# A change to a kernel

A Trainium2 kernel in raw Bass. Each change is traced through the code before it is run; then its result is given, and at the end why.

## The inputs

From the reference program:

~~~python
D_MODEL = 1024
BATCH = 1
SEQ = 512
DEPTH = 1
N_META = 16
EPS = 1e-6
ATT_HEADS = 8
ATT_HEAD_DIM = 64
ATT_WIDTH = ATT_HEADS * ATT_HEAD_DIM
Q_BLOCK = 128
HGRN_HEADS = 8
HGRN_K = 128
HGRN_V = 128
HGRN_KEY_WIDTH = HGRN_HEADS * HGRN_K
HGRN_WIDTH = HGRN_HEADS * HGRN_V
HGRN_CHUNK = 64
N_GROUPS = 4
EXPERTS_PER_GROUP = 8
N_EXPERTS = N_GROUPS * EXPERTS_PER_GROUP
TOP_K = 2
EXPERT_FF = 512
MOE_BLOCK = 128
IN_SIZES = (ATT_WIDTH, ATT_WIDTH, ATT_WIDTH, ATT_HEADS, HGRN_KEY_WIDTH, HGRN_KEY_WIDTH, HGRN_WIDTH, HGRN_WIDTH, D_MODEL, D_MODEL)
IN_WIDTH = sum(IN_SIZES)
D_FF = 2816
FOURIER_GROUPS = 8
FOURIER_GROUP_DIM = 64
D_FOURIER = FOURIER_GROUPS * FOURIER_GROUP_DIM
D_SCONV = 512
SCONV_WIDTH = 3
DN_HEADS = 4
DN_HEAD_DIM = 128
D_DN = DN_HEADS * DN_HEAD_DIM
DN_CONV_WIDTH = 3
CHUNK = 64
N_BRANCH = 3
PROJ_SIZES = (D_FOURIER, 3 * D_SCONV, 3 * D_DN, D_DN, 2 * DN_HEADS, 2 * DN_HEADS, N_BRANCH * D_MODEL)
_drawn_inputs = setup_inputs
def setup_inputs(seed=0):
    out = dict(first_inputs(seed))
    for name, value in second_inputs(seed + 1).items():
        if name != "x":
            out[name + "_2"] = value
    return out
def setup_inputs(seed=0):
    import zlib
    import numpy as np
    out = dict(_drawn_inputs(seed))
    spreads = {}
    factors = {'hgrn_norm_w': 3.416, 'b_router_group': 6.093, 'b_router_expert': 4.662, 'dn_norm_2': 3.91}
    for name, (base, spread) in spreads.items():
        noise = np.random.default_rng([zlib.crc32(name.encode()), seed]).standard_normal(out[name].shape)
        drawn = base * np.exp(spread * noise) if base else spread * noise
        out[name] = jnp.asarray(drawn.astype(out[name].dtype))
    for name, factor in factors.items():
        out[name] = (out[name] * factor).astype(out[name].dtype)
    return out
~~~

## The kernel

This version passes the check below. Parts that the changes do not touch are left out, as marked.

~~~python
from contextlib import ExitStack
import numpy as np
import concourse.bass as bass
from concourse import mybir
F32 = mybir.dt.float32
F32R = mybir.dt.float32r
I32 = mybir.dt.int32
U32 = mybir.dt.uint32
ALU = mybir.AluOpType
ACT = mybir.ActivationFunctionType
AX = mybir.AxisListType.X
MUL, ADD, SUB, MAX = ALU.mult, ALU.add, ALU.subtract, ALU.max
D, NM, S, L = 1024, 16, 512, 528
HF = 264
FF, NE, EFF = 2816, 32, 512
# ... lines 16 to 33 left out
    at, n = {}, 0
    for name, w in widths.items():
        at[name] = n
# ... lines 37 to 85 left out
    def next(self):
        self.n += 1
        return self.sem
# ... lines 89 to 91 left out
    def at(self, n):
        return self.sem, self.base + n
    def last(self):
        return self.sem, self.base + self.n
# ... lines 96 to 110 left out
    def dve(self, name):
        return self.take("dve", name)
# ... lines 113 to 125 left out
class K:
    def __init__(self, nc, a, out):
        self.nc, self.a, self.out = nc, a, out
        self.P, self.V, self.A, self.G, self.SP = nc.tensor, nc.vector, nc.scalar, nc.gpsimd, nc.sync
        self.sig = Signals(nc)
        self.ps = nc.alloc_psum_tensor("ps", [128, 8, 512], F32).ap()
# ... lines 132 to 145 left out
        self.uT, self.ul = self.both("uT", [128, 8, L])
        self.sq, self.rb = sb("sq", [128, 2, L]), sb("rb", [128, L])
        self.fin, self.eps2 = sb("fing", [128, 2, 8]), sb("eps2", [128, 1])
        self.ones, self.eps, self.warm = sb("o1", [128, 128]), sb("eps", [128, 1]), sb("warm", [128, 1])
# ... lines 150 to 153 left out
        at = -(-self.nc.sbuf_base // 32) * 32
        x = st.enter_context(self.nc.sbuf_tensor(name, shape, F32)).ap() if st else self.sb(name, shape)
        return x, self.nc.alloc_sbuf_tensor_at(name + "r", shape, F32R, offset=at).ap()
    def at(self, name, shape, offset, dt=F32):
        return self.nc.alloc_sbuf_tensor_at(name, shape, dt, offset=offset).ap()
    def high(self, st, name):
        self.uh = st.enter_context(self.nc.sbuf_tensor(name, [128, 8, L], F32R)).ap()
    def mm(self, out, lhsT, rhs, start, stop):
        return self.P.matmul(out, lhsT, rhs, start=start, stop=stop, skip_group_check=True)
# ... lines 163 to 179 left out
    def pair(self, n=3):
# ... lines 181 to 207 left out
    def chunk(self, i):
# ... lines 209 to 220 left out
def split(r0, r1):
# ... lines 222 to 263 left out
        sig = k.sig
# ... lines 265 to 312 left out
        k.A.activation(rb, rb, ACT.Exp, scale=-0.5).then_inc(self.root.next(), 1)
# ... lines 314 to 318 left out
        k.V.scalar_tensor_tensor(out=out[:, m, self.r0:L], in0=x[:, m, self.r0:L], scalar=w[m],
                                 in1=k.rb[:, 0:self.n], op0=MUL, op1=MUL).then_inc(self.scaled.next(), 1)
# ... lines 321 to 330 left out
        sig = k.sig
# ... lines 332 to 342 left out
        k.V.scalar_tensor_tensor(out=self.lo[:, m, c], in0=k.hT[:, m, c], scalar=self.gains[m],
                                 in1=self.hi[:, m, c].bitcast(F32), op0=MUL, op1=SUB).then_inc(self.parts.low.next(), 1)
# ... lines 345 to 372 left out
        k.A.activation(rb, rb, ACT.Exp, scale=-0.5).then_inc(self.root.next(), 1)
class Split:
    def __init__(self, k, name):
        self.k, self.place, self.size, self.before = k, [], [], {}
        self.cast, self.rest, self.used = k.sig.act("cast" + name), k.sig.dve("rest" + name), k.sig.pe("used" + name)
# ... lines 378 to 393 left out
    def rest_dve(self, i):
        if i < len(self.place):
            self.k.V.wait_ge(*self.cast.at(i + 1))
            high, low = self.halves(i)
# ... lines 398 to 403 left out
        self.before[i] = j
# ... lines 405 to 413 left out
        self.k, self.high, self.low = k, k.sig.act("high" + name), k.sig.dve("low" + name)
# ... lines 415 to 418 left out
        V, h = self.k.V, h.bitcast(F32)
# ... lines 420 to 454 left out
    def dve(self, read, W):
        k = self.k
        W.rest_dve(0)
        W.rest_dve(1)
        for m in range(10):
            if m < 8:
                self.n.scale_dve(k.hT, [k.vec["mix"][:, i:i + 1] for i in range(8)], k.uT, m, k.ld_h[m // 2].last())
            if m >= 2:
                self.n.low_dve(self.parts, m - 2, read.at(m - 1))
# ... lines 464 to 472 left out
        self.prob, self.probT = sb("P", [128, 3, L]), sb("PT", [128, 3, 5, 128])
        self.sm = sb("sm", [128, 3, 4])
        sig = k.sig
# ... lines 476 to 486 left out
        self.bank = {}
# ... lines 488 to 494 left out
        k, P = self.k, self.k.P
# ... lines 496 to 529 left out
        P = k.P
# ... lines 531 to 538 left out
        k, P = self.k, self.k.P
# ... lines 540 to 553 left out
        k, P = self.k, self.k.P
# ... lines 555 to 562 left out
        k, P = self.k, self.k.P
# ... lines 564 to 577 left out
        k, A = self.k, self.k.A
# ... lines 579 to 584 left out
        A.activation(f1, f1, ACT.Exp, scale=-1.0).then_inc(g.next(), 1)
        A.wait_ge(*g.last())
        A.activation(f1, f1, ACT.Ln, bias=1.0).then_inc(g.next(), 1)
# ... lines 588 to 611 left out
        k, A, i = self.k, self.k.A, p % 2
# ... lines 613 to 628 left out
        k, V = self.k, self.k.V
# ... lines 630 to 669 left out
        k, V, i = self.k, self.k.V, p % 2
# ... lines 671 to 687 left out
        sig = k.sig
        self.prod = sig.pe("bprod")
        self.sigm, self.mixed = sig.act("bsigm"), sig.dve("bmixed")
        self.part, self.chunk, self.bank = {}, {}, {}
# ... lines 692 to 695 left out
        self.chunk[m] = k.loads
        k.load(k.a["w_oa"][m, :, 1024:1536], 512, self.prod.at(m + 1))
    def pe(self, m, pair):
        k, P = self.k, self.k.P
# ... lines 700 to 719 left out
        k, A, i = self.k, self.k.A, self.part[m]
# ... lines 721 to 729 left out
    def dve(self, m):
        k, V = self.k, self.k.V
        self.W.ahead_dve(self.part[m])
        for _ in range(11):
            yield 1
        V.wait_ge(*self.sigm.at(m + 1))
        V.wait_ge(*self.prod.at(m + 1))
        if m == 0:
            V.wait_ge(*k.spilled.last())
        V.scalar_tensor_tensor(out=k.hT[:, m, NM:L], in0=self.gt[:, m % 2, :], scalar=1.0,
                               in1=k.ps[:, self.bank["prod", m], :], op0=ADD, op1=MUL).then_inc(self.mixed.next(), 1)
# ... lines 741 to 752 left out
class Hgrn:
# ... lines 754 to 764 left out
        sig = k.sig
# ... lines 766 to 779 left out
        self.bank = {}
# ... lines 781 to 786 left out
    def row(self):
# ... lines 788 to 814 left out
    def product_pe(self, n, h, r0, free):
        k, W = self.k, self.W
        wh, wl = W.halves_pe(self.part[n, h])
        self.bank[n, h] = b = self.pair()
        for t in range(8):
            for p, (w, x) in enumerate(((wh, k.uh), (wh, k.ul), (wl, k.uh))):
                for j, (c0, c1) in enumerate(split(r0, L)):
                    ins = k.mm(k.ps[:, b + j, 0:c1 - c0], w[t], x[:, t, c0:c1], t == 0 and p == 0, t == 7 and p == 2)
            if t < 7:
                yield 1
        ins.then_inc(W.used.next(), 1)
        k.give((b, b + 1), free.at(h + 1))
        yield 1
    def project_pe(self, h):
        k, P = self.k, self.k.P
# ... lines 830 to 841 left out
        k, P, i = self.k, self.k.P, h % 2
# ... lines 843 to 866 left out
    def output_pe(self, h, beat):
        k, P, i, i3 = self.k, self.k.P, h % 2, h % 3
# ... lines 869 to 887 left out
        if beat == 6:
            self.bank["sum", h] = b = self.row()
            P.wait_ge(*self.o_sq.at(h + 1))
            k.mm(k.ps[:, b, :], k.ones, k.sq[:, 0, 0:S], True, True).then_inc(self.sum.next(), 1)
            k.give((b,), self.o_log.at(h + 1))
    def act(self):
        A, lbv = self.k.A, self.lbv
# ... lines 895 to 921 left out
    def project_act(self, h):
        k, A, i, i3 = self.k, self.k.A, h % 2, h % 3
# ... lines 924 to 938 left out
        A.copy(two(self.vd), k.wide(self.bank["v", h])).then_inc(self.vd_out.next(), 1)
# ... lines 940 to 946 left out
        A.copy(self.vv[0:NM, i3, 0, :], k.ps[0:NM, b + 1, 0:128]).then_inc(self.v_out.next(), 1)
        yield 1
    def level_act(self, h, n):
        A, i = self.k.A, h % 2
# ... lines 951 to 962 left out
    def turn_act(self, h):
        k, A, i = self.k, self.k.A, h % 2
        A.wait_ge(*self.kturn.at(h + 1))
        A.copy(self.kdt[:, i, 1:5, :].rearrange("p a c -> p (a c)"), k.ps[:, 4, :])
        A.copy(self.kdt[0:NM, i, 0, :], k.ps[0:NM, 5, 0:128]).then_inc(self.kdt_out.next(), 1)
    def output_act(self, h, n):
        k, A, i = self.k, self.k.A, h % 2
# ... lines 970 to 982 left out
    def dve(self):
        k, V = self.k, self.k.V
        l0, l1 = k.vec["lb"][:, 0:8], k.vec["lb"][:, 8:16]
        m, x0, x1 = (self.lbv[:, j, :] for j in range(3))
        lb = self.lb
        V.tensor_tensor(m, l0, l1, MAX).then_inc(lb.next(), 1)
        V.wait_ge(*lb.last())
        V.tensor_tensor(x0, l0, m, SUB).then_inc(lb.next(), 1)
        V.tensor_tensor(x1, l1, m, SUB).then_inc(lb.next(), 1)
        V.wait_ge(*self.lbe.at(2))
        V.tensor_tensor(x1, x0, x1, ADD).then_inc(lb.next(), 1)
        V.wait_ge(*lb.last())
        V.reciprocal(x1, x1).then_inc(lb.next(), 1)
        V.wait_ge(*lb.last())
        V.tensor_tensor(x0, x0, x1, MUL).then_inc(lb.next(), 1)
        V.wait_ge(*lb.last())
        V.tensor_scalar(self.omv, x0, -1.0, 1.0, MUL, ADD).then_inc(lb.next(), 1)
        V.tensor_scalar(self.hn, k.vec["hn"], 0.5, None, MUL).then_inc(lb.next(), 1)
        fill = Fill()
        for h in range(10):
            fill.rest += ([self.project_dve(h)] if h < 8 else []) + [self.branch.dve(m) for m in BESIDE[h]]
            for n in range(8 if h else 0):
                if h == 9 and n in (4, 5):
                    self.ahead.rest_dve(n - 4)
                if h < 9:
                    self.level_dve(h - 1, n)
                fill(STEPS[h][0])
                if h >= 2:
                    self.output_dve(h - 2, n)
                fill(STEPS[h][1])
            fill(1000)
    def project_dve(self, h):
        k, V, W, i = self.k, self.k.V, self.W, h % 2
# ... lines 1016 to 1040 left out
    def level_dve(self, h, n):
        k, V, i = self.k, self.k.V, h % 2
        bb, kd = self.bb[:, i, :], self.kd[:, i, :]
        hs = 64 >> n
        if n < 7:
# ... lines 1046 to 1051 left out
            V.tensor_tensor(d3[:, :, 0:hs], ref, B[:, :, 0:hs], SUB).then_inc(self.d_sub.next(), 1)
            V.tensor_tensor(d3[:, :, hs:2 * hs], B[:, :, hs:2 * hs], ref, SUB).then_inc(self.d_sub.next(), 1)
        if n == 0:
            V.wait_ge(*self.E_out.at(h + 1))
            V.tensor_tensor(self.qe[:, i, :], self.q[:, i, :], self.E[:, i, NM:L], MUL).then_inc(self.qe_out.next(), 1)
            late = bb[:, NM:L].rearrange("p (c x) -> p c x", c=4)
            V.tensor_tensor(kd[:, NM:L].rearrange("p (c x) -> p c x", c=4),
                            late[:, :, 127:128].to_broadcast([128, 4, 128]), late, SUB).then_inc(self.kd_sub.next(), 1)
            V.tensor_tensor(kd[:, 0:NM], bb[:, NM - 1:NM].to_broadcast([128, NM]), bb[:, 0:NM], SUB).then_inc(
# ... lines 1061 to 1093 left out
        k, V, i, i3 = self.k, self.k.V, h % 2, h % 3
# ... lines 1095 to 1114 left out
class MixOut:
# ... lines 1116 to 1120 left out
        sig = k.sig
# ... lines 1122 to 1125 left out
        self.bank = {}
    def product_pe(self, i, xh, xl, r0, first, free):
        k = self.k
        w = self.W.halves_pe(i)
        self.bank[i] = b = k.pair()
        linear3(k, b, w, tiles(xh, 8), tiles(xl, 8), r0, r0 + S, first).then_inc(self.W.used.next(), 1)
        k.give((b, b + 1), free)
# ... lines 1133 to 1159 left out
        k, A, W = self.k, self.k.A, self.W
# ... lines 1161 to 1181 left out
    def dve(self):
        k, V, W = self.k, self.k.V, self.W
        for m in range(8):
            i = m % 2
            W.ahead_dve(2 * m)
            if m == 0:
                for x in range(8):
                    self.po.low_dve(self.oh[:, x, :], self.oH[:, x, :], self.oL[:, x, :], x)
            W.ahead_dve(2 * m + 1)
            V.wait_ge(*W.used.at(2 * m + 2))
            V.wait_ge(*self.sigm.at(m + 1))
            V.scalar_tensor_tensor(out=self.gt[:, i, :], in0=self.gt[:, i, :], scalar=1.0,
                                   in1=k.ps[:, self.bank[2 * m + 1], :], op0=ADD, op1=MUL).then_inc(
                self.gated.next(), 1)
            V.wait_ge(*self.gated.last())
            V.tensor_tensor(k.hT[:, m, NM:L], self.gt[:, i, :], k.hT[:, m, NM:L], ADD).then_inc(self.mixed.next(), 1)
        for m in range(8):
            self.pm.low_dve(k.hT[:, m, NM:L], k.uh[:, m, NM:L], k.ul[:, m, NM:L], m, W.used.at(16), scale=0.5)
        for m in range(8):
            W.ahead_dve(16 + m)
            V.wait_ge(*W.used.at(17 + m))
            if m == 0:
                V.wait_ge(*self.back.at(16))
            V.tensor_tensor(k.hT[:, m, NM:L], self.oh[:, m, :], k.ps[:, self.bank[16 + m], :], ADD).then_inc(
                self.h_out.next(), 1)
            if m >= 2:
                self.nrm.gather_dve(m - 1)
        self.nrm.gather_dve(7)
    def pool(self):
        k, G = self.k, self.k.G
        G.wait_ge(*self.po.low.at(8))
# ... lines 1213 to 1265 left out
class Route:
# ... lines 1267 to 1275 left out
        self.tokens, self.pair, self.gates = sb("rtok", [64, NOV]), sb("rpair", [128, NE // 2]), sb("rgates", [128, NBLK])
        self.row, self.rt = sb("rrow", [128, S]), sb("rroot", [128, 4])
# ... lines 1278 to 1287 left out
        sig = k.sig
# ... lines 1289 to 1297 left out
        self.rows = [sig.pdma(f"rows{i}") for i in range(4)]
        self.cleared = sig.pool("cleared")
        self.bank = {}
    def pe(self):
        k, P = self.k, self.k.P
# ... lines 1303 to 1348 left out
        A, ps, b = self.k.A, self.k.ps, self.bank["row", i]
# ... lines 1350 to 1353 left out
    def act(self):
        k, A = self.k, self.k.A
        self.norm.root_act()
        A.wait_ge(*self.tturn.at(1))
        A.copy(self.rt, k.ps[:, self.bank["lturn"] + 1, 0:4]).then_inc(self.rooted.next(), 1)
# ... lines 1359 to 1370 left out
    def pool(self):
        k, G = self.k, self.k.G
        G.dma_start(k.hT[:, :, 0:NM], k.a["m2T"]).then_inc(k.ld_m2.landing(), 16)
        for i in range(4):
            G.wait_ge(*self.rowed.at(2 * i + 2))
            G.dma_start(k.vrow[128 * i:128 * i + 128, :], self.sent[:, i, :]).then_inc(self.rows[i].landing(), 16)
        G.wait_ge(*self.rturn.at(4))
        G.memset(self.xg, 0.0).then_inc(self.cleared.next(), 1)
    def first_dve(self, out, eq, w):
        V, s, m = self.k.V, self.step, self.s[:, 3, 0:4]
# ... lines 1381 to 1385 left out
        V.tensor_tensor(out, eq, m.unsqueeze(2).to_broadcast(list(eq.shape)), ALU.is_equal).then_inc(s.next(), 1)
    def dve(self):
        k, V, mix, iota = self.k, self.k.V, self.mix, self.k.con["io"]
        for j in range(8):
            V.tensor_scalar(self.row[:, 64 * j:64 * j + 64], iota, 64.0 * j, None, ADD)
        V.tensor_scalar(self.io, iota, -1.0, 64.0, MUL, ADD).then_inc(self.step.next(), 1)
        V.wait_ge(*self.norm.root.at(1))
        for h, lgT in enumerate((self.lgT, self.lgT2)):
            V.wait_ge(*mix.logits.at(7 + h))
            p = slice(64 * h, 64 * h + 36)
            V.tensor_tensor(lgT, k.ps[p, mix.lg_bank, :], k.rb[p, 0:S], MUL).then_inc(self.lg_out.next(), 1)
        self.choose_dve()
        self.place_dve()
    def choose_dve(self):
        k, V, s = self.k, self.k.V, self.step
# ... lines 1401 to 1408 left out
        row = lambda x, n: x[:, 0:n].unsqueeze(1).to_broadcast([128, 4, n])
# ... lines 1410 to 1413 left out
        V.tensor_tensor(gd, gl, up(gm, 4), SUB).then_inc(self.gdiff.next(), 1)
        V.tensor_tensor(gx, gl, up(gm, 4), ALU.is_equal).then_inc(s.next(), 1)
# ... lines 1416 to 1429 left out
        V.tensor_tensor(e2, ee, up(v1, 32), ALU.is_equal).then_inc(s.next(), 1)
        self.first_dve(oh[:, 0], e2, row(down, 32))
        V.wait_ge(*s.last())
        V.scalar_tensor_tensor(out=ee, in0=oh[:, 0], scalar=-BIG, in1=ee, op0=MUL, op1=ADD).then_inc(s.next(), 1)
# ... lines 1434 to 1436 left out
        V.tensor_tensor(e2, ee, up(v2, 32), ALU.is_equal).then_inc(s.next(), 1)
        self.first_dve(oh[:, 1], e2, row(down, 32))
        V.tensor_tensor(v2, v2, v1, SUB).then_inc(self.vdiff.next(), 1)
# ... lines 1440 to 1455 left out
    def expert_dve(self):
        k, V, s = self.k, self.k.V, self.step
        prod = k.sq[:, 1, 0:256].rearrange("p (j e) -> p j e", j=8)
        V.tensor_tensor(prod, self.oh.rearrange("p k a e -> p (k a) e"),
                        k.con["io"][:, 0:32].unsqueeze(1).to_broadcast([128, 8, 32]), MUL).then_inc(s.next(), 1)
        V.wait_ge(*s.last())
        V.tensor_reduce(self.s[:, 7, :], prod, AX, ADD).then_inc(s.next(), 1)
    def place_dve(self):
        k, V, s = self.k, self.k.V, self.step
# ... lines 1465 to 1467 left out
        edge = self.row[:, 64:512:64]
        prod = k.sq[:, 0, 0:256].rearrange("p (k a e) -> p k a e", k=2, a=4)
# ... lines 1470 to 1476 left out
        V.tensor_tensor(prod, oh, k.ps[:, b, 0:128].rearrange("p (a e) -> p a e", a=4).unsqueeze(1).to_broadcast(
# ... lines 1478 to 1481 left out
        V.tensor_reduce(f(6), prod.rearrange("p k a e -> p (k a) e"), AX, ADD).then_inc(s.next(), 1)
        V.wait_ge(*s.last())
        V.tensor_tensor_scan(end, k.ones[:, 0:32], nob, 0.0, MUL, ADD).then_inc(s.next(), 1)
# ... lines 1485 to 1487 left out
        V.tensor_tensor(nob, end, nob, SUB).then_inc(s.next(), 1)
        V.tensor_reduce(f(9), past, AX, ADD).then_inc(s.next(), 1)
        V.wait_ge(*s.last())
        V.tensor_tensor(prod.rearrange("p k a e -> p (k a) e"), oh.rearrange("p k a e -> p (k a) e"),
                        nob.unsqueeze(1).to_broadcast([128, 8, 32]), MUL).then_inc(s.next(), 1)
        V.scalar_tensor_tensor(out=f(6), in0=f(9), scalar=-64.0, in1=f(6), op0=MUL, op1=ADD).then_inc(s.next(), 1)
        V.wait_ge(*s.last())
        V.tensor_reduce(f(8), prod.rearrange("p k a e -> p (k a) e"), AX, ADD).then_inc(s.next(), 1)
        V.tensor_tensor(self.R, iota.unsqueeze(1).to_broadcast([128, 8, 64]), f(6).unsqueeze(2).to_broadcast([128, 8, 64]),
                        ALU.is_equal)
# ... lines 1498 to 1500 left out
        V.scalar_tensor_tensor(out=f(11), in0=f(11), scalar=NE - 1.0, in1=f(7), op0=ADD, op1=SUB).then_inc(s.next(), 1)
        V.wait_ge(*s.last())
        V.scalar_tensor_tensor(out=f(10), in0=f(9), scalar=1.0, in1=f(11), op0=ALU.min, op1=MUL).then_inc(s.next(), 1)
# ... lines 1504 to 1506 left out
        V.tensor_tensor(here.rearrange("p k a n -> p (k a) n"), iota[:, 0:NBLK].unsqueeze(1).to_broadcast([128, 8, NBLK]),
                        f(10).unsqueeze(2).to_broadcast([128, 8, NBLK]), ALU.is_equal).then_inc(s.next(), 1)
# ... lines 1509 to 1516 left out
        V.tensor_scalar(self.idx, k.ps[:, b, 0:NE // 2], -1.0, float(S), MUL, ADD).then_inc(self.indexed.next(), 1)
        V.tensor_scalar(self.pair, k.ps[:, b, 0:NE // 2], -1.0, float(S), MUL, ADD).then_inc(self.given.next(), 1)
# ... lines 1519 to 1529 left out
        V.tensor_scalar(self.ov[:, 1:1 + NOV], self.ovf, NE - 1.0, None, ALU.min).then_inc(self.blocks.next(), 1)
        V.tensor_copy(self.ov[:, 0:1], end[0:1, 31:32]).then_inc(self.blocks.next(), 1)
class Experts:
    def __init__(self, k, st, route, more, free, nxt, ahead):
        self.nxt, self.ahead = nxt, ahead
        self.k, self.route, self.xg, self.idx = k, route, route.xg, route.idx
        sb = lambda name, shape, dt=F32: st.enter_context(k.nc.sbuf_tensor(name, shape, dt)).ap()
        self.more = more
        k.lend(*k.both("rmore", [128, more, SLOT], st), *free)
        self.xT, self.hT, self.ac = route.xT, route.hT, route.ac
        self.to = sb("eto", [128, 2, S], F32R)
        y, r = (x.rearrange("p a c -> p (a c)") for x in (k.uT, k.ul))
        part = lambda x, j: x[:, 1024 * j:1024 * j + 1024]
        self.yb, self.yl, self.yh = [part(y, j) for j in (0, 1)], [part(r, j) for j in (0, 1)], [part(r, j) for j in (2, 3)]
        self.chunk0 = k.loads
        sig = k.sig
        self.got = [sig.pdma(f"got{i}") for i in range(3)]
        self.xturn, self.hturn, self.into, self.outof = sig.pe("xturn"), sig.pe("hturn"), sig.pe("into"), sig.pe("outof")
# ... lines 1548 to 1554 stand in the diff
    def chunk_out(self, e):
        return self.chunk0 + (6 * e + 8 if e < NE - 1 else 6 * e + 4)
# ... lines 1557 to 1565 stand in the diff
            if e < NE:
                for c in range(4):
                    k.load(k.a["w_ein"][e, c], 2048, self.into.at(4 * e + c + 1))
            if e:
                for c in range(2):
                    k.load(k.a["w_eout"][e - 1, c], 2048, self.outof.at(2 * (e - 1) + c + 1))
        k.take_back(self.more)
    def pe(self):
        self.rows_pe(0)
# ... lines 1575 to 1599 stand in the diff
        k.mm(k.ps[:, b, :], self.yl[q % 2][:, c], self.to[:, q % 2, :], False, True).then_inc(self.comb.next(), 1)
        k.give((b,), self.added.at(n + 1))
    def rows_pe(self, e):
        k, b = self.k, self.bank("x", e)
        k.take(b)
        q, p = e // 2, slice(64 * (e % 2), 64 * (e % 2) + 64)
        k.P.wait_ge(*self.got[q % 3].at(16 * (q // 3 + 1)))
        for x in range(8):
# ... lines 1608 to 1614 stand in the diff
        for c in range(n):
            w = k.chunk(chunk + c)
            k.P.wait_ge(*k.there(chunk + c))
            for y in range(2):
                t = 2 * c + y
                for h in range(2):
# ... lines 1621 to 1628 stand in the diff
        k.take(b)
        k.P.wait_ge(*self.prod.at(e + 1))
        for x in range(4):
            ins = k.P.transpose(k.ps[:, b, 64 * x:64 * x + 64], self.ac[64:128, e % 2, 128 * x:128 * x + 128],
                                k.ident[64:128, 64:128])
        ins.then_inc(self.hturn.next(), 1)
        k.give((b,), self.h_out.at(e + 1))
    def act(self):
        k, A = self.k, self.k.A
        self.rows_act(0)
        for e in range(NE + 1):
            if e + 1 < NE:
# ... lines 1641 to 1643 left out
            if e < NE:
# ... lines 1645 to 1648 left out
                A.activation(self.ac[64:128, e % 2, :], k.ps[0:64, self.bank("in", e), :], ACT.Silu).then_inc(
                    self.silu.next(), 1)
            if e == NE:
                for i in range(3):
                    self.ahead.cast_act(i)
            if e:
                q, p = (e - 1) // 2, 64 * ((e - 1) % 2)
                A.wait_ge(*self.outof.at(2 * e))
                if q >= 2:
# ... lines 1658 to 1664 stand in the diff
    def rows_act(self, e):
        k, A = self.k, self.k.A
        A.wait_ge(*self.xturn.at(e + 1))
        if e >= 2:
            A.wait_ge(*self.into.at(4 * (e - 1)))
        A.copy(self.xT[:, e % 2].rearrange("p a c -> p (a c)"), k.ps[:, self.bank("x", e), :]).then_inc(
            self.x_out.next(), 1)
    def dve(self):
# ... lines 1673 to 1680 stand in the diff
                    V.wait_ge(*self.outof.at(2 * (e - 2)))
                V.tensor_copy(self.hT[:, (e - 1) % 2].rearrange("p a c -> p (a c)"),
                              k.ps[:, self.bank("h", e - 1), 0:256]).then_inc(self.h_out.next(), 1)
            if e < NE:
                h = self.ac[64:128, e % 2, :]
# ... lines 1686 to 1697 stand in the diff
                    self.y_dve.next(), 1)
                if p:
                    V.tensor_scalar(self.to[:, q % 2, :], self.route.row, pair[:, q:q + 1], None, ALU.is_equal).then_inc(
                        self.ones.next(), 1)
# ... lines 1702 to 1707 stand in the diff
        if n >= 8:
            k.V.wait_ge(*self.added.at(n - 7))
        k.V.tensor_tensor(h, h, k.ps[:, self.bank("to", n), :], ADD).then_inc(self.added.next(), 1)
    def first_pool(self):
        self.k.G.wait_ge(*self.route.cleared.at(1))
        self.k.G.wait_ge(*self.route.indexed.at(1))
        for q in range(3):
            self.gather_pool(q)
    def pool(self):
        k, G = self.k, self.k.G
        for q in range(3, NE // 2):
# ... lines 1719 to 1725 left out
class Overflow:
    def __init__(self, k, st, route):
        self.k, self.route, self.idx, self.ov = k, route, route.more, route.ov
# ... lines 1729 to 1731 left out
        self.hT, self.yb = sb("ovhT", [128, 4, 64]), sb("ovy", [64, D])
        self.tk, self.gt, self.to = sb("ovt", [64, 1]), sb("ovg", [64, 1]), sb("ovto", [64, S])
        sem = lambda n: Sig(k.nc.alloc_semaphore("over_" + n), 0, n)
        self.turned, self.into, self.outof = sem("turned"), sem("into"), sem("outof")
# ... lines 1736 to 1738 left out
    def run(self, count, *before):
        k, nc = self.k, self.k.nc
        with nc.If(count > 0):
# ... lines 1742 to 1744 left out
            with nc.Fori(0, NOV) as j:
                with nc.If(j < count):
                    e = k.SP.value_load(self.ov[0:1, bass.ds(j + 1, 1)], min_val=0, max_val=NE - 1)
# ... lines 1748 to 1756 left out
                    for s in (self.turned, self.into, self.outof, self.picked, self.moved, self.gated, self.summed,
# ... lines 1758 to 1775 left out
    def pe(self):
        k, P = self.k, self.k.P
# ... lines 1778 to 1794 left out
        for c in range(2):
# ... lines 1796 to 1800 left out
            ins.then_inc(self.outof.next(), 1)
        P.wait_ge(*self.summed.at(2))
        for m in range(8):
            ins = k.mm(k.ps[:, m, :], self.yb[:, 128 * m:128 * m + 128], self.to, True, True)
        ins.then_inc(self.spread.next(), 1)
    def act(self):
        k, A = self.k, self.k.A
        A.wait_ge(*self.into.at(4))
        A.activation(self.hb[:, 0, :], k.ps[0:64, 1, :], ACT.Silu).then_inc(self.silu.next(), 1)
    def dve(self, j):
        k, V = self.k, self.k.V
        V.memset(self.xg, 0.0).then_inc(self.picked.next(), 1)
        V.tensor_copy(self.ix, self.idx[:, bass.ds(j, 1)]).then_inc(self.picked.next(), 1)
        V.tensor_copy(self.tk, self.route.tokens[:, bass.ds(j, 1)]).then_inc(self.picked.next(), 1)
        V.tensor_copy(self.gt, self.route.gates[0:64, bass.ds(j + NE, 1)]).then_inc(self.picked.next(), 1)
        V.wait_ge(*self.turned.at(1))
        V.tensor_copy(self.xT.rearrange("p a c -> p (a c)"), k.ps[:, 0, :]).then_inc(self.moved.next(), 1)
        V.wait_ge(*self.silu.at(1))
        V.wait_ge(*self.picked.at(4))
        V.scalar_tensor_tensor(out=self.hb[:, 1, :], in0=self.hb[:, 0, :], scalar=self.gt, in1=k.ps[0:64, 2, :], op0=MUL,
                               op1=MUL).then_inc(self.gated.next(), 1)
        V.tensor_scalar(self.to, self.route.row[0:64], self.tk, None, ALU.is_equal).then_inc(self.moved.next(), 1)
        V.wait_ge(*self.turned.at(2))
        V.tensor_copy(self.hT.rearrange("p a c -> p (a c)"), k.ps[:, 3, 0:256]).then_inc(self.moved.next(), 1)
        V.wait_ge(*self.outof.at(2))
        for c in range(2):
            V.tensor_copy(self.yb[:, 512 * c:512 * c + 512], k.ps[0:64, 4 + c, :]).then_inc(self.summed.next(), 1)
        V.wait_ge(*self.spread.at(1))
        for m in range(8):
            h = k.hT[:, m, NM:L]
            ins = V.tensor_tensor(h, h, k.ps[:, m, :], ADD)
        ins.then_inc(self.summed.next(), 1)
class BlockEnd:
    def __init__(self, k):
        self.k, sig = k, k.sig
# ... lines 1836 to 1849 left out
        k, V, g, fin = self.k, self.k.V, self.k.vec["fin"], self.k.fin
# ... lines 1851 to 1856 left out
        k, V, x = self.k, self.k.V, self.k.hT[:, :, 0:NM]
# ... lines 1858 to 1869 left out
        k, A, rb = self.k, self.k.A, self.k.rb[:, 0:NM]
# ... lines 1871 to 1874 left out
        A.activation(rb, rb, ACT.Exp, scale=-0.5).then_inc(self.mroot.next(), 1)
    def act(self, added, W):
        k, A = self.k, self.k.A
        k.table(ACT.Ln)
        A.wait_ge(*self.small.at(6))
        A.copy(k.uh[:, :, 0:NM], self.um).then_inc(self.mhigh.next(), 1)
        for m in range(8):
            A.wait_ge(*added.at(4 * NE - 7 + m))
# ... lines 1883 to 1893 left out
    def dve(self, exp, W):
        k, V, um = self.k, self.k.V, self.um
        V.tensor_tensor(um, k.hT[:, :, 0:NM], k.vec["g"][:, 0:8].unsqueeze(2).to_broadcast([128, 8, NM]), MUL).then_inc(
            self.small.next(), 1)
        add = lambda m: exp.add_dve(4 * NE - 8 + m)
        V.wait_ge(*self.mhigh.at(1))
        V.tensor_tensor(self.lo[:, :, 0:NM], um, k.uh[:, :, 0:NM].bitcast(F32), SUB).then_inc(self.mlow.next(), 1)
        add(0)
        add(1)
        for m in range(6):
            add(m + 2)
            self.low_dve(m)
        self.low_dve(6)
        self.low_dve(7)
        W.rest_dve(3)
        for m in range(8):
            sq, w = self.squares[:, m, :], k.fin[:, 0, m:m + 1]
            V.wait_ge(*self.square.at(m + 1))
            if m:
                V.wait_ge(*self.gathered.at(m))
                V.scalar_tensor_tensor(out=self.acc, in0=sq, scalar=w, in1=self.acc, op0=MUL, op1=ADD).then_inc(
                    self.gathered.next(), 1)
            else:
                V.tensor_scalar(self.acc, sq, w, None, MUL).then_inc(self.gathered.next(), 1)
    def low_dve(self, m):
        k = self.k
        k.V.wait_ge(*self.parts.high.at(m + 1))
        k.V.scalar_tensor_tensor(out=self.lo[:, m, NM:L], in0=k.hT[:, m, NM:L], scalar=k.fin[:, 1, m:m + 1],
                                 in1=k.uh[:, m, NM:L].bitcast(F32), op0=MUL, op1=SUB).then_inc(self.parts.low.next(), 1)
# ... lines 1923 to 1931 left out
    def sum_pe(self):
# ... lines 1933 to 1935 left out
        k.mm(k.ps[:, 6, :], k.ones, self.acc, True, True).then_inc(self.sumsq.next(), 1)
# ... lines 1937 to 1943 left out
        k.A.activation(rb, rb, ACT.Exp, scale=-0.5).then_inc(self.root.next(), 1)
# ... lines 1945 to 1949 left out
    def mean_pe(self):
# ... lines 1951 to 1953 left out
        k.mm(k.ps[:, b, :], k.ones, self.squares[:, 0, :], True, True).then_inc(self.mean.next(), 1)
# ... lines 1955 to 1967 left out
def experts(k, mix, free, kept):
    W = Split(k, "f1")
    end = BlockEnd(k)
    with ExitStack() as st:
        route = Route(k, st, mix, end)
# ... lines 1973 to 1977 left out
        with ExitStack() as st2:
# ... lines 1979 to 1983 left out
            for eng in (k.P, k.V, k.A, k.G, k.SP):
                eng.wait_ge(*route.blocks.last())
# ... lines 1986 to 2002 left out
class Ffn:
# ... lines 2004 to 2028 left out
    def row(self, x):
# ... lines 2030 to 2080 left out
    def pe(self):
# ... lines 2082 to 2085 left out
        for g in range(3):
# ... lines 2087 to 2096 left out
            for m in range(8):
# ... lines 2098 to 2101 left out
                linear3(k, b, w, [self.hh[:, x, :] for x in hs], [self.hl[:, x, :] for x in hs],
                        r0, L, None if m else self.ph.low, 8 * g).then_inc(self.W.used.next(), 1)
# ... lines 2104 to 2137 left out
    def dve(self):
        k, r0, V, W, y, nxt = self.k, self.r0, self.k.V, self.W, self.k.uT, self.nxt
        rb = self.row(k.rb[:, 0:L - r0])
        for g in range(3):
            for j in range(self.NT[g]):
# ... lines 2143 to 2148 left out
                V.tensor_tensor(self.row(s), self.acc(self.bank[i]), rb, MUL).then_inc(self.rooted.next(), 1)
# ... lines 2150 to 2153 left out
                V.tensor_tensor(self.row(s), self.acc(self.bank[i + 1]), self.row(s), MUL).then_inc(self.mixed.next(), 1)
                V.wait_ge(*self.mixed.last())
                V.tensor_tensor(self.row(s), self.row(s), rb, MUL).then_inc(self.prod.next(), 1)
# ... lines 2157 to 2187 left out
    def add_dve(self, m):
        k, V, r0 = self.k, self.k.V, self.r0
        h = k.hT[:, m, r0:L]
        V.wait_ge(*self.post.scaled.at(m + 1))
        V.scalar_tensor_tensor(out=h, in0=k.uT[:, m, r0:L], scalar=0.5, in1=h, op0=MUL, op1=ADD).then_inc(
            self.added.next(), 1)
    def out_sp(self):
        k, SP = self.k, self.k.SP
        for m in range(8):
            SP.wait_ge(*self.added.at(m + 1))
# ... lines 2198 to 2223 left out
class Decays:
# ... lines 2225 to 2265 left out
    def row_dve(self, W, i):
        k, V = self.k, self.k.V
        V.wait_ge(*W.used.at(i + 1))
        V.tensor_tensor(two(self.bl), k.wide(self.bank["row"], 16), two(k.rb[0:16, :]), MUL).then_inc(self.row_out.next(), 1)
# ... lines 2270 to 2282 left out
    def pe2(self):
# ... lines 2284 to 2289 left out
        k.mm(k.ps[0:C2, b, 96:144], k.ones[0:C2, 0:C2], g, True, True).then_inc(self.cums.next(), 1)
        k.give((b, b + 1), self.el_sub.at(1))
    def dve2(self):
# ... lines 2293 to 2298 left out
        V.tensor_tensor(self.el, v8(96), self.cum, SUB).then_inc(self.el_sub.next(), 1)
# ... lines 2300 to 2308 left out
class ConvFourier:
# ... lines 2310 to 2393 left out
    def act(self):
        k, A = self.k, self.k.A
        W = self.W
        for j in range(4):
# ... lines 2398 to 2402 left out
            A.copy(two(self.uf[:, i, 0:L]), k.wide(self.bank[j, 3])).then_inc(self.f_out.next(), 1)
# ... lines 2404 to 2407 left out
            A.copy(two(self.bt[:, i]), k.wide(self.bank[j, 0])).then_inc(self.b_out.next(), 1)
            W.ahead_act(part[1])
            A.wait_ge(*W.used.at(part[1] + 1))
            A.copy(two(self.ct[:, i]), k.wide(self.bank[j, 1])).then_inc(self.c_out.next(), 1)
# ... lines 2412 to 2423 left out
        for j in range(4):
# ... lines 2425 to 2427 left out
            A.copy(self.cq[:, j % 2, :], k.ps[:, self.bank["big", j] + 1, 0:LF]).then_inc(self.q_out.next(), 1)
# ... lines 2429 to 2573 left out
    def dve(self, m):
        k, V, W, gt = self.k, self.k.V, self.W, self.gt
        mg = k.hT[:, m, NM:L]
        for what in "fs":
            for _ in range(5):
                yield 1
            W.ahead_dve(self.part[what, m])
            for _ in range(3):
                yield 1
        for _ in range(3):
            yield 1
        V.wait_ge(*self.prod.at(2 * m + 1))
        if m == 0:
            V.wait_ge(*k.spilled.last())
        V.scalar_tensor_tensor(out=mg, in0=gt[:, 0, :], scalar=1.0, in1=k.ps[:, self.bank["F", m], :], op0=ADD,
                               op1=MUL).then_inc(self.f_out.next(), 1)
        for _ in range(4):
            yield 1
        V.wait_ge(*self.prod.at(2 * m + 2))
        V.scalar_tensor_tensor(out=gt[:, 1, :], in0=gt[:, 1, :], scalar=1.0, in1=k.ps[:, self.bank["S", m], :], op0=ADD,
                               op1=MUL).then_inc(self.s_mul.next(), 1)
        V.wait_ge(*self.s_mul.last())
        V.tensor_tensor(mg, mg, gt[:, 1, :], ADD).then_inc(self.s_out.next(), 1)
        yield 1
        for _ in range(5):
            yield 1
        W.ahead_dve(self.part["d", m])
        for _ in range(3):
            yield 1
# ... lines 2603 to 2611 left out
class DeltaNet:
# ... lines 2613 to 2676 left out
    def beside(self):
# ... lines 2678 to 2690 left out
    def at(self, x, d, n):
        return x[:, d, C2 * n:C2 * n + C2]
    def row(self, b):
# ... lines 2694 to 2720 left out
    def product_pe(self, n, h, r0, free):
        k, W = self.k, self.W
        wh, wl = W.halves_pe(self.weights[n, h])
        self.bank[n, h] = b = self.beside()
        for t in range(8):
            for p, (w, x) in enumerate(((wh, k.uh), (wh, k.ul), (wl, k.uh))):
                for j, (c0, c1) in enumerate(split(r0, L)):
                    ins = k.mm(k.ps[:, b + j, 0:c1 - c0], w[t], x[:, t, c0:c1], t == 0 and p == 0, t == 7 and p == 2)
            if t < 7:
                yield 1
        ins.then_inc(W.used.next(), 1)
        k.give((b, b + 1), free)
        yield 1
# ... lines 2734 to 2940 left out
    def project_act(self, h):
        k, A, W = self.k, self.k.A, self.W
        late = 4 if h else 0
# ... lines 2944 to 3050 left out
    def dve(self):
        V = self.k.V
        V.memset(self.xb, 0.0).then_inc(self.zero.next(), 1)
        fill = Fill()
        fill.rest.append(self.project_dve(0))
        fill(1000)
        for h in range(4):
            fill.rest += self.stream(h, self.z_dve, self.gates_dve, self.project_dve)
            self.prepare_dve(h, fill)
            self.decay_dve(h, fill)
            for m in range(1, 7):
                self.invert_dve(h, m, fill)
            for d in range(2):
                V.tensor_tensor(self.k.sq[:, d, :], self.source("q", h), self.EG[:, d, :], MUL).then_inc(
                    self.qd_out.next(), 1)
                fill(2)
            for step in range(NC2):
                for d in range(2):
                    self.step_dve(h, step, d, fill)
            self.finish_dve(h, fill)
            fill(1000)
# ... lines 3072 to 3088 left out
    def project_dve(self, h):
        W = self.W
        late = 5 if h else 0
# ... lines 3092 to 3229 left out
class MixerEnd:
# ... lines 3231 to 3346 left out
    def add_dve(self, m):
        k, V = self.k, self.k.V
        V.wait_ge(*self.post.scaled.at(m + 1))
        if m == 0:
            V.wait_ge(*self.h_back.at(16))
        h = k.hT[:, m, NM:L]
        V.tensor_tensor(h, h, self.gb[:, m, NM:L], ADD).then_inc(self.added.next(), 1)
def mixer(k, norm, nxt, kept):
    with ExitStack() as st:
# ... lines 3356 to 3381 left out
        free = [s.last() for s in net.sigs + [gates.sent, k.spilled]]
# ... lines 3383 to 3464 left out
def program(nc, a, out):
# ... lines 3466 to 3468 left out
    mix, free = block1(k)
    with ExitStack() as k.st:
        norm, W, free = experts(k, mix, free, kept)
# ... lines 3472 to 3477 left out
        last, free = mixer(k, mixed, second, kept)
# ... lines 3479 to 3493 left out
~~~

## The check

Each version is built for the chip and then run in the instruction-level simulator with its race detector on. The run must end, and the outputs must be finite and agree with the reference within bounds. A version can fail by a data race, a semaphore race, a deadlock, NaN or inf, wrong values, a read of memory that it has not written, or a refusal by the build. The simulator fills memory that was never written with NaN and refuses most reads of bytes that still belong to an earlier tile.

## Change 1, to the kernel above

~~~diff
--- before.py
+++ after.py
@@ -1548,7 +1548,7 @@
         self.comb = sig.pe("ecomb")
         self.x_out, self.silu, self.y_act, self.high = sig.act("exout"), sig.act("silu"), sig.act("ey"), sig.act("eyhigh")
         self.prod, self.h_out, self.y_dve, self.low = sig.dve("eprod"), sig.dve("ehout"), sig.dve("ey"), sig.dve("eylow")
-        self.ones, self.added = sig.dve("eones"), sig.dve("eadded")
+        self.ones, self.added, self.split = sig.dve("eones"), sig.dve("eadded"), sig.dve("esplit")
         self.sigs = [self.added, self.outof, self.silu]
     def chunk_in(self, e):
         return self.chunk0 + (6 * e - 2 if e else 0)
@@ -1557,9 +1557,17 @@
     def bank(self, what, e):
         if what == "to" and e >= 4 * NE - 8:
             return 6 + e % 2
-        return {"x": (0, 0), "in": (2, 3), "h": (4, 4), "out": (6, 7), "to": (1, 5)}[what][e % 2]
+        if what == "to":
+            return (1, 3, 5, 7)[e % 4]
+        if what == "in" and e == 1:
+            return 3
+        return {"x": 0, "in": 2, "h": 4, "out": 6}[what]
     def steps(self, e):
         return range(4 * (e - 3), 4 * (e - 3) + 4) if e >= 3 else ()
+    def early(self, e):
+        return self.steps(e) if e < NE else self.steps(e)[:2]
+    def late(self, e):
+        return () if e < NE else self.steps(e)[2:]
     def sp(self):
         k = self.k
         for e in range(NE + 1):
@@ -1575,25 +1583,24 @@
         for e in range(NE + 1):
             if e < NE:
                 self.product_pe("in", e, self.xT[:, e % 2], self.chunk_in(e), 4, self.x_out.at(e + 1), self.into,
-                                self.steps(e), self.prod.at(e + 1))
+                                self.prod.at(e + 1))
                 if e == 0:
                     self.nxt.meta_pe()
-            else:
-                for n in self.steps(e)[0:3]:
-                    self.to_pe(n)
             if e + 1 < NE:
                 self.rows_pe(e + 1)
             if e:
                 self.turn_pe(e - 1)
-                for n in self.steps(e)[3:]:
+                for n in self.early(e):
                     self.to_pe(n)
                 self.product_pe("out", e - 1, self.hT[:, (e - 1) % 2], self.chunk_out(e - 1), 2, self.h_out.at(e),
-                                self.outof, (), self.y_act.at(e), self.y_dve.at(e))
+                                self.outof, self.y_act.at(e), self.y_dve.at(e))
+                for n in self.late(e):
+                    self.to_pe(n)
     def to_pe(self, n):
         k, b, (q, m) = self.k, self.bank("to", n), divmod(n, 8)
         k.take(b)
         if m == 0:
-            k.P.wait_ge(*self.low.at(q + 1))
+            k.P.wait_ge(*self.low.at(q + 2 if q == NE // 2 - 1 else q + 1))
             k.P.wait_ge(*self.ones.at(q + 1))
         c = slice(128 * m, 128 * m + 128)
         k.mm(k.ps[:, b, :], self.yh[q % 2][:, c], self.to[:, q % 2, :], True, False)
@@ -1608,7 +1615,7 @@
             ins = k.P.transpose(k.ps[:, b, 64 * x:64 * x + 64], self.xg[p, q % 3, 128 * x:128 * x + 128], k.ident[p, p])
         ins.then_inc(self.xturn.next(), 1)
         k.give((b,), self.x_out.at(e + 1))
-    def product_pe(self, what, e, x, chunk, n, ready, used, beside, *free):
+    def product_pe(self, what, e, x, chunk, n, ready, used, *free):
         k, b = self.k, self.bank(what, e)
         k.take(b)
         k.P.wait_ge(*ready)
@@ -1621,8 +1628,6 @@
                     o = 1024 * y + 512 * h
                     ins = k.mm(k.ps[64 * h:64 * h + 64, b, :], x[:, t, :], w[:, o:o + 512], t == 0, t == 2 * n - 1)
             ins.then_inc(used.next(), 1)
-            if beside and c:
-                self.to_pe(beside[c - 1])
         k.give((b,), *free)
     def turn_pe(self, e):
         k, b = self.k, self.bank("h", e)
@@ -1658,7 +1663,10 @@
                     A.wait_ge(*self.comb.at(8 * (q - 1)))
                 A.copy(self.yb[q % 2][p:p + 64, 0:512], k.ps[0:64, self.bank("out", e - 1), :]).then_inc(
                     self.y_act.next(), 1)
-                if p:
+                if e > NE - 2:
+                    A.wait_ge(*self.y_act.at(e))
+                    A.copy(self.yh[q % 2][p:p + 64, 0:512], self.yb[q % 2][p:p + 64, 0:512]).then_inc(self.high.next(), 1)
+                elif p:
                     A.wait_ge(*self.y_dve.at(e))
                     A.wait_ge(*self.y_act.at(e))
                     A.copy(self.yh[q % 2], self.yb[q % 2]).then_inc(self.high.next(), 1)
@@ -1673,8 +1681,6 @@
         k, V = self.k, self.k.V
         gates, pair = self.route.gates, self.route.pair
         for e in range(NE + 1):
-            for n in self.steps(e)[0:3]:
-                self.add_dve(n)
             if e:
                 V.wait_ge(*self.hturn.at(e))
                 if e >= 3:
@@ -1686,12 +1692,14 @@
                 V.wait_ge(*self.silu.at(e + 1))
                 V.scalar_tensor_tensor(out=h, in0=h, scalar=gates[64:128, e:e + 1], in1=k.ps[64:128, self.bank("in", e), :],
                                        op0=MUL, op1=MUL).then_inc(self.prod.next(), 1)
-            for n in self.steps(e)[3:]:
+            for n in self.early(e):
                 self.add_dve(n)
             if e == NE:
                 for i in range(3):
                     self.ahead.rest_dve(i)
-            if e:
+            if e > NE - 2:
+                self.last_dve(e)
+            elif e:
                 q, p = (e - 1) // 2, 64 * ((e - 1) % 2)
                 V.wait_ge(*self.outof.at(2 * e))
                 V.tensor_copy(self.yb[q % 2][p:p + 64, 512:1024], k.ps[64:128, self.bank("out", e - 1), :]).then_inc(
@@ -1702,6 +1710,29 @@
                     V.wait_ge(*self.high.at(q + 1))
                     V.tensor_tensor(self.yl[q % 2], self.yb[q % 2], self.yh[q % 2].bitcast(F32), SUB).then_inc(
                         self.low.next(), 1)
+    def last_dve(self, e):
+        k, V = self.k, self.k.V
+        q, p = (e - 1) // 2, 64 * ((e - 1) % 2)
+        rows = slice(p, p + 64)
+        y, yh, yl = (x[q % 2][rows] for x in (self.yb, self.yh, self.yl))
+        V.wait_ge(*self.outof.at(2 * e))
+        if p:
+            V.tensor_copy(yh[:, 512:1024], k.ps[64:128, self.bank("out", e - 1), :]).then_inc(self.split.next(), 1)
+            V.wait_ge(*self.split.last())
+            V.tensor_tensor(yl[:, 512:1024], k.ps[64:128, self.bank("out", e - 1), :], yh[:, 512:1024].bitcast(F32),
+                            SUB).then_inc(self.y_dve.next(), 1)
+        else:
+            V.tensor_scalar(self.to[:, q % 2, :], self.route.row, self.route.pair[:, q:q + 1], None, ALU.is_equal).then_inc(
+                self.ones.next(), 1)
+            V.tensor_copy(y[:, 512:1024], k.ps[64:128, self.bank("out", e - 1), :]).then_inc(self.y_dve.next(), 1)
+            V.wait_ge(*self.y_dve.at(e))
+            V.tensor_copy(yh[:, 512:1024], y[:, 512:1024]).then_inc(self.split.next(), 1)
+            V.wait_ge(*self.split.last())
+            V.tensor_tensor(yl[:, 512:1024], y[:, 512:1024], yh[:, 512:1024].bitcast(F32), SUB).then_inc(self.split.next(), 1)
+        V.wait_ge(*self.high.at(e - NE // 2))
+        V.tensor_tensor(yl[:, 0:512], y[:, 0:512], yh[:, 0:512].bitcast(F32), SUB).then_inc(self.low.next(), 1)
+        for n in self.late(e):
+            self.add_dve(n)
     def add_dve(self, n):
         k, h = self.k, self.k.hT[:, n % 8, NM:L]
         k.V.wait_ge(*self.comb.at(n + 1))
~~~

### Trace

1. The hunks, in order.
   - 1548: new DVE semaphore `split` ("esplit").
   - 1557: `bank` becomes x 0, in 2 (3 for e=1), h 4, out 6, to (1,3,5,7) by n%4. The last eight "to" stay on 6 and 7. New `early` and `late`.
   - 1575: PE places its `to_pe` calls before the out product, and two after it at e=NE. The last q waits `low` at q+2.
   - 1608, 1621: `product_pe` loses `beside`.
   - 1658: for e > NE-2, ACT copies one 64-row, 512-column part of `yb` into `yh` and increments `high` each time.
   - 1673, 1686: DVE adds move after `prod`, and e > NE-2 goes to `last_dve`.
   - 1702: `last_dve` touches `yb`, `yh`, `yl`, `to`, `split`, `y_dve`, `high`, `low`, `ones`.

2. Steps and banks, with NE=32. `steps(3)` is 0..3, and `steps(31)` is 112..115. `steps(32)` is 116..119, so early is 116,117 and late is 118,119. BlockEnd adds 120..127. Every n from 0 to 127 is added once, in order. The "to" banks are n%4: 0→1, 1→3, 2→5, 3→7, and 119→7. For n=120 the bank is 6 and for 121 it is 7. Bank 6 is released by the last out product with `y_act.at(32)` and `y_dve.at(32)`. Bank 7 is released by `added.at(120)`. The single "in" product on bank 3 is e=1, released by `prod.at(2)` before n=1 takes the bank at e=3. The banks are consistent.

3. Does serialising "in" on bank 2, "out" on bank 6 and moving the adds make a cycle? At e=10, PE runs in(10), which needs `prod.at(10)`. DVE issued that in trip 9, before its wait on `outof`. PE then runs rows(11), turn(9), to 28..31 and out(9). `to_pe(28)` takes bank 1, which needs `added.at(25)` from trip 9. DVE trip 10 waits `hturn`, then `silu.at(11)`, then adds 28..31, then waits `outof.at(20)`. PE reaches each producer without needing a later DVE item.
   At e=32, PE does 116, 117, out(31), 118, 119. DVE does adds 116 and 117, waits `outof.at(64)`, then adds 118 and 119 at the end of `last_dve`. No cycle shows here.

4. Does PE's wait on `low` count correctly? In trips e=2,4,..,30, `elif e:` with p=64 increments `low` once each, 15 in all, the 15th for q=14. `last_dve` adds the 16th at e=31 and the 17th at e=32. For q=15 PE waits `q + 2` = 17. For q=14 it waits 15. `ones` gets its 16th increment at e=31, and PE waits 16. These agree.

5. Are the `last_dve` overwrites safe? At e=31, q=15, and `q % 2` = 1 is the slot of q=13, read by n=104..111. DVE has already run `add_dve(112..115)`, each after `comb.at(n + 1)`, so those matmuls are over. ACT waits `self.comb.at(8 * (q - 1))` = 112, which covers n=111. Writing `to[:, 1]`, `yh` and `yl` is therefore ordered against PE's old reads.

6. Are the new operands legal? The PSUM reads are at partitions 64..127, with SBUF output rows 0..63 or 64..127. The subtraction in the p=64 case has one PSUM input, within the Trainium skill's PSUM rule of at most one PSUM tensor input for VectorE. In the p=0 case both SBUF inputs start at partition 0. The upper-half reads are ordered: `yh[:, 512:1024]` is written under `split` and awaited by `self.split.last()`, while `y` is awaited by `self.y_dve.at(e)`. In the p=64 case `y_dve` is incremented by the second PSUM reader, so bank 6 is not freed early.

7. The left half crosses engines: ACT writes `yb[...,0:512]` and `yh[...,0:512]`, and DVE reads both. DVE's wait is `V.wait_ge(*self.high.at(e - NE // 2))`. Which value is needed? `high` increments in ACT:
   - e=2: `elif p`, count 1 (q=0). DVE waits `high.at(q + 1)` = 1.
   - e=16: q=7, count 8.
   - e=30: q=14, count 15. DVE waits 15.
   - e=31: new branch, one increment, count 16.
   - e=32: new branch, one increment, count 17.

   The new wait gives 31 − 16 = 15 at e=31 and 32 − 16 = 16 at e=32. Each is one less than the increment belonging to that trip's copy.

8. Is the missing order supplied another way at e=31? The DVE stream for this trip is `hturn.at(31)`, `silu.at(32)`, adds 112..115 through `comb`, then `outof.at(62)`, its own `y_dve` and `split`, then `high.at(15)`. DVE already passed the last of these in trip 30. ACT's order is A.copy into `yb[1][0:64, 0:512]` after `outof.at(62)`, then `y_act.at(31)`, then the copy into `yh`.
   `silu.at(32)` might carry an order, but the printed ACT loop issues silu(31) (the 32nd) in its `if e < NE` part, before the `yb` copy of the same trip. `outof.at(62)` is a PE event that precedes the copy. `comb` up to 116 concerns q=14, whose `low.at(15)` rests on `high` 15. Nothing DVE has observed comes after ACT's two trip-31 copies.
   So `V.tensor_tensor(yl[:, 0:512], y[:, 0:512], yh[:, 0:512]...)` reads rows 0..63 of slot 1 unordered with both ACT writes.

9. The same test at e=32: `high.at(16)` is met by ACT's trip-31 copy. The trip-32 copies write rows 64..127 of `yb[1]` and `yh[1]`, after `outof.at(64)`. DVE waits only for `outof.at(64)`, `split` and 16, so this read is unordered as well. DVE's `y_dve` and `split` steps take time, but time is no order. When DVE wins, `yl` holds the low part of q=13's old values.

10. Could another failure come first? The banks and counts of steps 2 to 4 let the run reach trip 31, and the memory read there was written earlier, so a never-written read is unlikely. The wait on `high` is met by increments of a single in-order ACT chain, so it is a short count and not an ambiguous semaphore. Wrong values are possible depending on timing. The absence of an ordering edge holds on every schedule, so the forecast is a data race between ACT's writes of the left half of `yb` and `yh` and DVE's subtraction at e=31.

Verdict before the run: it fails with a data race (chance of passing: 4 in 100).

### Result

The version failed with a data race.

~~~text
RaceCondition: Single-core race (core 0)
READ(uT) without proper synchronization with prior op WRITE(uT) which is Activation instruction #532, but this READ is only synchronized with Activation instructions through #531.
Prior Instruction I-9716 : ACT TensorCopy wait:S[pe_ecomb74]>=112 out=[dt.float32@uT_set+1024:[[4224, 64], [1, 512]]] in=[dt.float32@ps_set+3072:[[4096, 64], [1, 512]]]  update:S[act_ey77]++1
Current Instruction I-10338 : DVE TensorTensor wait:S[act_eyhigh78]>=15 out=[dt.float32r@uTr_50_set+1024:[[4224, 64], [1, 512]]] in=[dt.float32@uT_set+1024:[[4224, 64], [1, 512]], dt.float32@uTr_50_set+3072:[[4224, 64], [1, 512]]] op=AluOpType.subtract  update:S[dve_eylow82]++1
~~~

## Trying a fix

Step 7 found this fault, and step 8 its order. The message's DVE subtraction waits `act_eyhigh78` >= 15, which is 31 - 16 at e=31; the prior ACT copy is the trip-31 write of `yb`. Counts 16 and 17 are needed, so the index lacks one.

~~~diff
--- before.py
+++ after.py
@@ -1730,5 +1730,5 @@
             V.wait_ge(*self.split.last())
             V.tensor_tensor(yl[:, 512:1024], y[:, 512:1024], yh[:, 512:1024].bitcast(F32), SUB).then_inc(self.split.next(), 1)
-        V.wait_ge(*self.high.at(e - NE // 2))
+        V.wait_ge(*self.high.at(e - NE // 2 + 1))
         V.tensor_tensor(yl[:, 0:512], y[:, 0:512], yh[:, 0:512].bitcast(F32), SUB).then_inc(self.low.next(), 1)
         for n in self.late(e):
~~~

The waits become 16 at e=31 and 17 at e=32, the increments of those trips' ACT copies into `yh`; each copy waits `y_act.at(e)`, so `yb` is ordered too. ACT needs only `comb` 112, `outof` and its own counts there, and DVE increments `y_dve` before the wait, so bank 6 is still released. No cycle appears. The remaining risk is a second fault in `BlockEnd` or its left-out lines. Chance of passing: 88 in 100.

The patched version passed the check.

The passing run confirms that waits of 16 and 17 remove the reported race and that the rest of the change runs to the end; no chip run was made. The patch cures the fault and gives up nothing of the change. No other printed place needs mending. The forecast's "ACT needs only `comb` 112, `outof` and its own counts" leaves out `self.ahead.cast_act(i)`, which ACT runs first at e=32. The body of that call is not printed, so only the run shows that it closes no cycle.

## Why change 1 failed

A DVE read of bytes that ACT writes needs a wait that cannot be met before that write is over, be it on the write's own increment or on one ordered after it. Before the change each pair made one `high` increment, after a copy of the whole tile, and `self.high.at(q + 1)` named that very increment. On a chip nothing else orders the pair either: DVE could subtract q=13's leftovers or a half-written tile, so harm is possible there; not run.

The trace in hindsight. The forecast of a data race was right. Step 7 decided it with its counts, and step 8 ruled out `silu`, `outof` and `comb` as substitute orders. The message confirms the e=31 read against ACT's write of `yb`.

Step 9 is false in "DVE waits only for `outof.at(64)`, `split` and 16". Trip 32 also waits `hturn.at(32)`, `outof.at(60)`, `comb.at(117)` and `comb.at(118)`, and the `cast` counts inside `self.ahead.rest_dve(i)`. ACT's `cast_act` calls precede its trip-32 copies, so none of these closes the read and the finding stands. Step 8's list of the trip-31 stream likewise leaves out `outof.at(58)`, a PE event before ACT's trip-31 copies, which changes nothing.

The first run stopped before the e=32 read, and the patched version's wait of 17 closes it. The passing run also bears out, for the checker, what steps 2 to 6 found on banks, deadlock and operands.

To carry over. When a loop's last trips increment a semaphore once per trip instead of once per pair, recount the total before the first special trip and check that each new wait cannot be met before its own trip's write is over. Here a count one short is met by the increment before it, and does not order the read after this trip's write.
